# A change to a kernel

A Trainium2 kernel in raw Bass. Each change is traced through the code before it is run; then its result is given, and at the end why.

## The inputs

From the reference program:

~~~python
D_MODEL = 1024
BATCH = 1
SEQ = 512
DEPTH = 2
N_HEADS = D_MODEL // 128
HEAD_DIM = 64
ATTN_W = N_HEADS * 2 * HEAD_DIM
CONV_CH = D_MODEL
CONV_K = 31
D_FF = ((8 * D_MODEL // 3 + 255) // 256) * 256
NUM_BUCKETS = 32
MAX_DISTANCE = 128
Q_BLOCK = 128
N_BRANCH = 2
MIX_IN = 3 * ATTN_W + 2 * CONV_CH + N_BRANCH * D_MODEL
N_MOD = 9
EPS = 1e-6
kernel_name = "hybrid_diffattn_conformer_conv_macaron_adaln"
_drawn_inputs = setup_inputs
def setup_inputs(seed: int = 0) -> dict:
    key = jax.random.key(seed)
    ks = jax.random.split(key, 32)
    def nrm(k, shape, scale):
        return jax.random.normal(k, shape, jnp.float32) * scale
    def gain(k, shape):
        return 1.0 + 0.05 * jax.random.normal(k, shape, jnp.float32)
    L, D = DEPTH, D_MODEL
    return {
        "x": nrm(ks[0], (BATCH, SEQ, D), 1.0),
        "c": nrm(ks[1], (BATCH, D), 1.0),
        "ffn1_norm": gain(ks[2], (L, D)),
        "ffn1_w_in": nrm(ks[3], (L, D, 2 * D_FF), D ** -0.5),
        "ffn1_w_out": nrm(ks[4], (L, D_FF, D), D_FF ** -0.5),
        "mix_norm": gain(ks[5], (L, D)),
        "w_mix_in": nrm(ks[6], (L, D, MIX_IN), D ** -0.5),
        "lambda_q1": nrm(ks[7], (L, HEAD_DIM), 0.1),
        "lambda_k1": nrm(ks[8], (L, HEAD_DIM), 0.1),
        "lambda_q2": nrm(ks[9], (L, HEAD_DIM), 0.1),
        "lambda_k2": nrm(ks[10], (L, HEAD_DIM), 0.1),
        "subln_gain": gain(ks[11], (L, 2 * HEAD_DIM)),
        "w_attn_branch": nrm(ks[12], (L, ATTN_W, D), ATTN_W ** -0.5),
        "conv_dw": nrm(ks[13], (L, CONV_K, CONV_CH), CONV_K ** -0.5),
        "conv_dw_bias": nrm(ks[14], (L, CONV_CH), 0.02),
        "conv_ln_gain": gain(ks[15], (L, CONV_CH)),
        "conv_ln_bias": nrm(ks[16], (L, CONV_CH), 0.02),
        "w_conv_branch": nrm(ks[17], (L, CONV_CH, D), CONV_CH ** -0.5),
        "w_mix_out": nrm(ks[18], (L, D, D), D ** -0.5),
        "ffn2_norm": gain(ks[19], (L, D)),
        "ffn2_w_in": nrm(ks[20], (L, D, 2 * D_FF), D ** -0.5),
        "ffn2_w_out": nrm(ks[21], (L, D_FF, D), D_FF ** -0.5),
        "ada_w": nrm(ks[22], (L, D, N_MOD * D), 0.5 * D ** -0.5),
        "ada_b": nrm(ks[23], (L, N_MOD * D), 0.02),
        "rel_bias": nrm(ks[24], (N_HEADS, NUM_BUCKETS), 0.5),
        "final_norm": gain(ks[25], (D,)),
    }
def setup_inputs(seed=0):
    import zlib
    import numpy as np
    out = dict(_drawn_inputs(seed))
    spreads = {}
    factors = {'ffn1_norm': 5.051,
     'mix_norm': 4.316,
     'lambda_q1': 5.259,
     'lambda_k1': 59.56,
     'lambda_q2': 8.0,
     'lambda_k2': 8.0,
     'subln_gain': 6.356,
     'conv_dw_bias': 8.0,
     'conv_ln_gain': 6.245,
     'conv_ln_bias': 28.801,
     'ffn2_norm': 5.474}
    for name, (base, spread) in spreads.items():
        noise = np.random.default_rng([zlib.crc32(name.encode()), seed]).standard_normal(out[name].shape)
        drawn = base * np.exp(spread * noise) if base else spread * noise
        out[name] = __import__('jax').numpy.asarray(drawn.astype(out[name].dtype))
    for name, factor in factors.items():
        out[name] = (out[name] * factor).astype(out[name].dtype)
    return out
~~~

## The kernel

This version passes the check below. Parts that the changes do not touch are left out, as marked.

~~~python
import math
from contextlib import ExitStack
import numpy as np
import concourse.bass as bass
from concourse import mybir
from concourse.bass import ds
F32 = mybir.dt.float32
F32R = mybir.dt.float32r
ACT = mybir.ActivationFunctionType
ALU = mybir.AluOpType
P = 128
D = 1024
TOK = 512
DEPTH = 2
HEADS = D // 128
HD = 64
CK = 31
PADL = CK - 1
FF = ((8 * D // 3 + 255) // 256) * 256
# ... lines 20 to 23 left out
KT = D // P
FT = FF // P
QB = TOK // P
NMOD = 9
# ... lines 28 to 39 stand in the diff
    out, at = {}, 0
    for name, n in sizes.items():
# ... lines 42 to 44 left out
PAIR0, PAIRS = starts(PH_PAIRS)
USE0, USES = starts(PH_USES)
AUXN = 3 + HEADS + 2
AUX_NORM = (0, 1, AUXN - 1)
# ... lines 49 to 52 left out
UNITS = 3 * KT + HEADS + KT
UNIT_NORM = (0, KT, UNITS - KT)
# ... lines 55 to 60 stand in the diff
PC = PC_ADA + NMOD * KT
DVE_TAPS = CK
# ... lines 63 to 77 left out
def build(nc, a, onehot, out):
    ctx = ExitStack()
    names = {}
    def sem(name):
        if name not in names:
            names[name] = ctx.enter_context(nc.semaphore(name))
        return names[name]
    place = [(nc.sbuf_base + 31) // 32 * 32]
    def at(name, shape, dt, offset=None):
        size = int(np.prod(shape[1:])) * 4
        if offset is None:
            offset = place[0]
            place[0] += (size + 31) // 32 * 32
        assert offset + size <= nc.sbuf_usable_end - 64, name
        return nc.alloc_sbuf_tensor_at(name, shape, dt, offset=offset)
# ... lines 93 to 95 left out
    HHI = at("h_hi", [P, KT, TOK], F32R)
    HLO = at("h_lo", [P, KT, TOK], F32R)
    r0 = place[0]
# ... lines 99 to 102 left out
    SQ = at("squares", [P, TOK], F32)
    SSUM = at("running_sum", [P, TOK], F32)
    RSTD = at("rstd", [P, TOK], F32)
    T = [at(f"scaled{i}", [P, TOK], F32) for i in range(2)]
    F = [at(f"full{i}", [P, TOK], F32) for i in range(2)]
# ... lines 108 to 113 left out
    MR = at("mod_rows", [P, TOK], F32)
    ACCH = at("ada_acc_hi", [P, D], F32R, raw_at)
    ACCL = at("ada_acc_lo", [P, D], F32R, raw_at + 4 * KB)
    SELR = at("row_select_r", [P, 64 + ROWS_MAX - 1], F32R)
    SEL = at("row_select", [P, 64 + ROWS_MAX - 1], F32)
# ... lines 119 to 122 left out
    PT2 = at("params2", [P, 2 * KT], F32)
    CA = at("c_act", [P, KT], F32)
# ... lines 125 to 130 stand in the diff
    root_warm = at("root_warm", [P, 1], F32)
    lam_dot = at("lam_dot", [P, 2 * DEPTH], F32)
# ... lines 133 to 139 left out
    SHI = at("s_hi", [P, FT, TOK], F32R, r0)
    SLO = at("s_lo", [P, FT, TOK], F32R, r0 + FT * TOK * 4)
    AOHI = at("ao_hi", [P, KT, TOK], F32R, r0)
    AOLO = at("ao_lo", [P, KT, TOK], F32R, r0 + 16 * KB)
    C = at("conv", [P, KT, TOK], F32, r0 + 32 * KB)
# ... lines 145 to 151 stand in the diff
    VT = at("v_t", [P, TOK], F32, ph + 4 * KB)
    OT = at("o_t", [P, TOK], F32, mr0)
    V = at("v", [P, QB, P], F32, ph + 6 * KB)
    WT = at("weights_t", [P, QB, TOK], F32, ph + 8 * KB)
    GB = at("gate_b", [P, KT, TOK], F32, ph)
    CLO = at("conv_lo", [P, KT, TOK], F32R, ph + 16 * KB)
    PR = [[at(f"probs{par}_{m}", [P, (3 + par) * P], F32, ph + 16 * KB + par * 3 * KB + m * (3 + par) * 512)
# ... lines 159 to 163 left out
    XS = at("x_rows", [P, QB, D], F32, r0 + 64 * KB)
# ... lines 165 to 174 left out
    CWR = at("tap_rows", [P, DEPTH, D], F32, h0)
    YO = at("y_rows", [P, QB, D], F32, r0)
    bank = [ctx.enter_context(nc.psum_tensor(f"bank{i}", [P, TOK], F32)) for i in range(8)]
    G = bank[0:2]
    S = bank[2:4]
    TP = bank[4:6]
    O = bank[6]
    AUX = bank[7]
    ROW_BANKS = ((O, AUX), (TP[1], TP[0]))
    def flat(t):
        return t[:, :, :].rearrange("p k t -> p (k t)")
    def tile(view, j, width=TOK):
        return view[:, ds(j * width, width)]
# ... lines 188 to 193 stand in the diff
    w_mix = a["w_mix_in"].rearrange("l (k p) f -> p (l k) f", p=P)
    w_ab = a["w_attn_branch"].rearrange("l (k p) f -> p (l k) f", p=P)
# ... lines 196 to 202 left out
    w_used = [sem(f"w_used{s}") for s in range(2)]
    acc_read = [sem(f"acc_read{b}") for b in range(2)]
    @block.sync
    def _(sp):
        def slab(pair, slot, src, n=8):
            sp.wait_ge(w_lo[slot], pair)
            sp.dma_start(raw[slot][:, 0:n, :], src).then_inc(w_raw[slot], 16)
# ... lines 210 to 213 left out
        for l in range(DEPTH):
            rows = [("ffn1_norm", KT), ("mix_norm", KT), ("ffn2_norm", KT), ("conv_dw_bias", KT),
                    ("conv_ln_gain", KT), ("conv_ln_bias", KT), ("subln_gain", 1), ("ada_b", NMOD * KT)]
            r = 0
            for name, n in rows:
# ... lines 219 to 225 stand in the diff
                    p = pair + PAIR0[f"ffn{w + 1}_in"] + i
                    slab(p, 0, cols(w_in[w], l * KT, 8, i * P))
# ... lines 228 to 252 left out
    def _(pool):
# ... lines 254 to 264 left out
        def ada_chunk(layer, m, seq):
            for k in range(KT):
                if k < 4:
                    pool.wait_ge(sem("mod_summed"), seq + 1)
                else:
                    pool.wait_ge(sem("ada_step"), seq * KT + (k - 3))
                pool.dma_start(ada_raw[k % 4][:, :], w_ada[:, ds(layer * KT + k, 1), ds(m * D, D)].rearrange("p o f -> p (o f)"))\
                    .then_inc(sem(f"ada_in{k % 4}"), 16)
# ... lines 273 to 288 stand in the diff
            act.wait_ge(w_raw[slot], (pair + 1) * 16)
            act.wait_ge(w_used[slot], pair)
            act.activation(whi[slot][:, 0:n, :], raw[slot][:, 0:n, :], ACT.Copy).then_inc(w_hi[slot], 1)
        def root(aux, unit, scale=1.0):
            act.activation(root_warm[:, :], eps[:, :], ACT.Sqrt)
            act.wait_ge(sem("aux_ready"), aux + 1)
            act.wait_ge(sem("unit_t"), unit)
            act.activation(RSTD[:, :], AUX[:, :], ACT.Sqrt, bias=eps[:, 0:1], scale=scale).then_inc(sem("aux_read"), 1)
        def unit_split(u, b, first, hi, func, scale, bias):
            act.wait_ge(sem("unit_t"), u + 1)
            act.wait_ge(sem("unit_lo"), u if first else u - 1)
            act.activation(F[b][:, :], T[b][:, :], func, bias=bias, scale=scale).then_inc(sem("unit_f"), 1)
            act.activation(hi, T[b][:, :], func, bias=bias, scale=scale).then_inc(sem("unit_hi"), 1)
# ... lines 302 to 313 stand in the diff
            act.activation(SQ[:, :], tile(X2, j), ACT.Square).then_inc(sem("sq_ready"), 1)
        act.dma_start(PV2[KT:2 * KT, :], a["c"][0, :].rearrange("(r c) -> r c", c=P)).then_inc(sem("rows2_in"), 16)
# ... lines 316 to 331 left out
            act.activation(SQ[:, :], bank[2 + j % 2][:, :], ACT.Square).then_inc(sem("sq_ready"), 1)
# ... lines 333 to 350 left out
            act.wait_ge(sem(f"br_out{i}"), 16 * len(range(i, HEADS, len(BR))))
        act.wait_ge(sem("lam_dots"), 2 * DEPTH)
# ... lines 353 to 368 stand in the diff
                    act.wait_ge(acc_read[0], u)
                    act.activation(T[0][:, :], G[0][:, :], ACT.Tanh, scale=0.5).then_inc(sem("g_tanh"), 1)
                    w_hi_part(p + 1, 1)
                    act.wait_ge(acc_read[1], u + 1)
# ... lines 373 to 385 stand in the diff
                                   TP[i % 2][:, 0:(i + 1) * P].rearrange("p (j t) -> p j t", t=P),
                                   ACT.Copy).then_inc(sem("wt_ready"), 1)
                def head_output(hh):
                    act.wait_ge(sem("o_ready"), hh + 1)
                    act.activation(OT[:, :], O[:, :], ACT.Copy).then_inc(sem("o_copied"), 1)
                    act.activation(SQ[:, :], O[:, :], ACT.Square).then_inc(sem("o_read"), 1)
                def mix(h, first):
                    hh = l * HEADS + h
                    p = l * PAIRS + PAIR0["mix"] + h * 3
                    b = l * USES + USE0["mix"] + h * 3
                    def exps(i):
                        par, si, n = i % 2, hh * 4 + (QB - 1 - i), (i + 1) * P
                        for m in range(2):
                            act.wait_ge(sem("max_done"), si * 2 + (m + 1))
                            act.activation(PR[par][m][:, 0:n], PR[par][m][:, 0:n], ACT.Exp, bias=nmx[:, par, m:m + 1],
                                           scale=-1.0, accum_out=rsum[:, par, m:m + 1]).then_inc(sem("exp_done"), 1)
                    def first_map(i):
                        par, si, n = i % 2, hh * 4 + (QB - 1 - i), (i + 1) * P
# ... lines 404 to 419 stand in the diff
                    if not first:
                        unit_hi(l * UNITS + UNIT_HEAD + h - 1, 0, tile(AOHI2, h - 1))
# ... lines 422 to 473 left out
                with act.Fori(0, KT // 2) as i:
                    for t in range(2):
                        w_hi_part(l * PAIRS + PAIR0["brb"] + i + 1, t)
                        act.wait_ge(sem("merged"), l * KT + i * 2 + (t + 1))
# ... lines 478 to 485 stand in the diff
            act.activation(YO[:, :, j * P:(j + 1) * P], TP[j % 2][:, :].rearrange("p (t c) -> p t c", c=P), ACT.Copy)\
                .then_inc(sem("y_ready"), 1)
        act.wait_ge(sem("bt_in"), 16 * (DEPTH * HEADS + 1))
    @block.vector
    def _(dve):
        def w_lo_part(pair, slot, n=8):
            dve.wait_ge(w_hi[slot], pair + 1)
            dve.tensor_tensor(wlo[slot][:, 0:n, :], raw[slot][:, 0:n, :], whi[slot][:, 0:n, :].bitcast(F32),
                              ALU.subtract).then_inc(w_lo[slot], 1)
        def clear_sum():
            dve.memset(SSUM[:, :], 0.0).then_inc(sem("ssum_clear"), 1)
        def sum_cleared(count):
            dve.wait_ge(sem("ssum_clear"), count)
# ... lines 499 to 503 left out
            dve.wait_ge(sem("unit_hi"), u if first else u - 1)
            dve.tensor_tensor(T[b][:, :], src, RSTD[:, :], ALU.mult).then_inc(sem("unit_t"), 1)
        def unit_gain(u, b, first, src, gain):
            dve.wait_ge(sem("unit_lo"), u if first else u - 1)
            dve.scalar_tensor_tensor(out=T[b][:, :], in0=src, scalar=gain, in1=RSTD[:, :],
                                     op0=ALU.mult, op1=ALU.mult).then_inc(sem("unit_t"), 1)
        def unit_lo(u, b, lo, hi, shift=None):
            dve.wait_ge(sem("unit_hi"), u + 1)
            if shift is None:
                ins = dve.tensor_tensor(lo, T[b][:, :], hi.bitcast(F32), ALU.subtract)
            else:
                ins = dve.scalar_tensor_tensor(out=lo, in0=T[b][:, :], scalar=shift, in1=hi.bitcast(F32),
                                               op0=ALU.add, op1=ALU.subtract)
            ins.then_inc(sem("unit_lo"), 1)
# ... lines 518 to 524 stand in the diff
                if j < KT:
                    unit_gain(u + j, j % 2, j == 0, X[:, j, :], AC[:, k, j:j + 1])
# ... lines 527 to 532 stand in the diff
                                     op0=ALU.mult, op1=ALU.add).then_inc(acc_read[t], 1)
        def add_square(n8, j):
            dve.wait_ge(sem("sq_ready"), n8 + j + 1)
            dve.wait_ge(sem("ssum_add"), n8 + j)
            dve.tensor_tensor(SSUM[:, :], SSUM[:, :], SQ[:, :], ALU.add).then_inc(sem("ssum_add"), 1)
# ... lines 538 to 548 left out
        def chunk_parts(seq):
            dve.wait_ge(sem("ada_step"), (seq + 1) * KT)
            dve.tensor_copy(ACCH[:, :], ACC[:, :]).then_inc(sem("acc_hi"), 1)
            dve.wait_ge(sem("acc_hi"), seq + 1)
            dve.tensor_tensor(ACCL[:, :], ACC[:, :], ACCH[:, :].bitcast(F32), ALU.subtract).then_inc(sem("acc_parts"), 1)
        def mod_rows(turn):
            dve.wait_ge(sem("mod_summed"), turn + 1)
            dve.wait_ge(sem("mod_turned"), turn)
            dve.tensor_copy(MR[0:64, :], O[0:64, :]).then_inc(sem("mod_copied"), 1)
        def mod_columns(layer, hc, rows, turn):
            dve.wait_ge(sem("mod_turned"), turn + 1)
            dve.tensor_tensor(MODC[:, ds(layer * (NMOD * KT) + hc * 4, rows * 4)], O[:, 0:rows * 4],
                              PT[:, ds(layer * PC + PC_ADA + hc * 4, rows * 4)], ALU.add).then_inc(sem("modc_ready"), 1)
        def scale_columns(l, k):
            return dve.scalar_tensor_tensor(out=AC[:, k, :], in0=MODC[:, ds(l * (NMOD * KT) + (3 * k + 1) * KT, KT)],
                                            scalar=1.0, in1=PT[:, ds(l * PC + PC_NORM[k], KT)], op0=ALU.add, op1=ALU.mult)
# ... lines 565 to 574 left out
        acc = ACC0[:, :]
# ... lines 576 to 592 left out
        for l in range(DEPTH):
            for n in range(2):
                dve.tensor_tensor_reduce(LV[:, l, 2 * n, :], LV[:, l, 2 * n, :], LV[:, l, 2 * n + 1, :], 1.0, 0.0,
                                         ALU.mult, ALU.add, lam_dot[:, 2 * l + n:2 * l + n + 1]).then_inc(sem("lam_dots"), 1)
        for l in range(DEPTH):
            dve.wait_ge(sem("ptp_ready"), l + 2)
# ... lines 599 to 606 stand in the diff
            dve.scalar_tensor_tensor(out=nlam[:, l:l + 1], in0=lam_exp[:, 2 * l + 1:2 * l + 2], scalar=lam_init,
                                     in1=lam_exp[:, 2 * l:2 * l + 1], op0=ALU.subtract, op1=ALU.subtract)\
                .then_inc(sem("lam_ready"), 1)
# ... lines 610 to 622 stand in the diff
                    w_lo_part(p + 1, 0)
                    dve.wait_ge(sem("g_tanh"), (l * 2 + w) * FT + i + 1)
                    dve.wait_ge(acc_read[1], u)
# ... lines 626 to 632 left out
                    dve.wait_ge(sem("s_lo"), (l * 2 + w) * FT + i)
                    dve.tensor_tensor(F[0][:, :], G[1][:, :], T[1][:, :], ALU.mult).then_inc(acc_read[1], 1)
                    dve.wait_ge(sem("s_hi"), (l * 2 + w) * FT + i + 1)
                    dve.tensor_tensor(tile(SLO2, i), F[0][:, :], tile(SHI2, i).bitcast(F32), ALU.subtract)\
# ... lines 637 to 660 stand in the diff
                    for m in range(6):
                        p = l * PAIRS + PAIR0[n_out] + i * 3 + m // 2
                        if w == 0:
                            seq = l * NMOD + CHUNK_SEQ[n_out] + i
                            if m == 5:
# ... lines 666 to 692 stand in the diff
                def taps(h, lo, hi):
# ... lines 694 to 717 left out
                def mix(h, first):
# ... lines 719 to 725 left out
                    def scores(i):
                        par, r, n = i % 2, QB - 1 - i, (i + 1) * P
                        si = hh * 4 + r
                        dve.wait_ge(sem("s_ready"), si + 1)
                        dve.wait_ge(sem("t_ready"), si - 1 if r >= 2 else hh * 4)
                        dve.memset(spare[:, 0:1], 0.0)
                        for m in range(2):
                            dve.tensor_tensor_reduce(PR[par][m][:, 0:n], S[m][:, 0:n], BT[:, TOK - n:TOK], 1.0, FAR,
                                                     ALU.add, ALU.min, nmx[:, par, m:m + 1]).then_inc(sem("max_done"), 1)
# ... lines 735 to 741 left out
                    def combine(i):
# ... lines 743 to 746 left out
                        dve.wait_ge(sem("first_scaled"), si + 1)
# ... lines 748 to 757 stand in the diff
                    conv(17, 19)
                    dve.wait_ge(sem("bt_in"), (hh + 1) * 16)
# ... lines 760 to 851 left out
                clear_sum()
# ... lines 853 to 862 stand in the diff
            if j >= 2:
                dve.wait_ge(sem("yt_ready"), j - 1)
            dve.scalar_tensor_tensor(out=T[j % 2][:, :], in0=X[:, j, :], scalar=PT2[:, j:j + 1], in1=RSTD[:, :],
                                     op0=ALU.mult, op1=ALU.mult).then_inc(sem("unit_t"), 1)
    @block.tensor
    def _(pe):
        def slab(pair, slot, acc, hi, lo, k0=0, n=8, first=True, last=True, ready=None, at=()):
            pe.wait_ge(w_hi[slot], pair + 1)
            pe.wait_ge(w_lo[slot], pair + 1)
            for k in range(n):
# ... lines 873 to 876 left out
                wh, wl = whi[slot][:, k, :], wlo[slot][:, k, :]
                pe.matmul(acc, wh, hi[:, k0 + k, :], start=first and k == 0, stop=False)
# ... lines 879 to 888 stand in the diff
                        pe.wait_ge(w_hi[slot], pair + 1)
                        pe.wait_ge(w_lo[slot], pair + 1)
# ... lines 891 to 901 stand in the diff
        def norm_mean(aux, n8):
            pe.wait_ge(sem("ssum_add"), n8)
            mean(aux, SSUM[:, :])
        def mod_sum(turn, src, rows):
            pe.wait_ge(sem("modc_ready"), turn)
            for r in range(rows):
                mm = pe.matmul(O[0:64, :], SEL[:, ROWS_MAX - 1 - r:ROWS_MAX - 1 - r + 64],
                               src[:, r * TOK:(r + 1) * TOK], start=(r == 0), stop=(r == rows - 1))
            mm.then_inc(sem("mod_summed"), 1)
        def mod_sum_parts(turn):
            pe.wait_ge(sem("acc_parts"), turn)
            pe.wait_ge(sem("modc_ready"), turn)
            for r in range(2):
                one = SELR[:, ROWS_MAX - 1 - r:ROWS_MAX - 1 - r + 64]
                pe.matmul(O[0:64, :], one, ACCH[:, r * TOK:(r + 1) * TOK], start=(r == 0), stop=False)
                mm = pe.matmul(O[0:64, :], one, ACCL[:, r * TOK:(r + 1) * TOK], start=False, stop=(r == 1))
            mm.then_inc(sem("mod_summed"), 1)
        def mod_turn(turn, rows):
            pe.wait_ge(sem("mod_copied"), turn + 1)
            for q in range(4):
                mm = pe.matmul(O[:, q:4 * rows:4], MR[0:64, q * P:(q + 1) * P], ident[0:64, 0:rows], start=True, stop=True)
            mm.then_inc(sem("mod_turned"), 1)
# ... lines 924 to 928 left out
                pe.wait_ge(sem("sq_ready"), j - 1)
# ... lines 930 to 937 left out
        for l in range(DEPTH):
            for h in range(HEADS):
                mm = pe.transpose(G[l][:, h * CK:(h + 1) * CK], CWR[0:CK, l, h * P:(h + 1) * P], ident[0:CK, 0:CK])
# ... lines 941 to 954 left out
        pe.wait_ge(sem("ada0_step"), KT)
# ... lines 956 to 966 stand in the diff
                    pe.wait_ge(acc_read[0], u)
# ... lines 968 to 988 stand in the diff
                        t, g = m // 3, m % 3
                        if g == 0:
                            pe.wait_ge(acc_read[t], l * USES + USE0[n_out] + i)
                        k0 = sum(OUTG[:g])
                        pe.wait_ge(sem("s_lo"), (l * 2 + w) * FT + (k0 + OUTG[g]))
                        slab(l * PAIRS + PAIR0[n_out] + i * 3 + m // 2, m % 2, G[t][:, :], SHI, SLO,
                             k0, OUTG[g], g == 0, g == 2,
                             at={2: lambda: mod_sum_parts(seq + 1)} if w == 0 and m == 5 else {})
                    if w == 0:
# ... lines 998 to 1004 stand in the diff
                    if i == 2:
                        pe.wait_ge(sem("v_ready"), hh + 1)
                    elif i < 2:
                        pe.wait_ge(sem("wt_ready"), si - 1)
                    for j in range(i + 1):
                        mm = pe.transpose(TP[i % 2][:, j * P:(j + 1) * P], PR[i % 2][0][:, j * P:(j + 1) * P], ident[:, :])
                    mm.then_inc(sem("t_ready"), 1)
                def values(hh):
                    pe.wait_ge(sem("wt_ready"), hh * 4 + 4)
                    pe.wait_ge(sem("o_read"), hh)
                    for j in range(QB):
                        mm = pe.matmul(O[:, j * P:TOK], V[:, j, :], WT[:, j, j * P:TOK], start=(j == 0), stop=(j == QB - 1))
                    mm.then_inc(sem("o_ready"), 1)
                def head_mean(h):
                    pe.wait_ge(sem("o_read"), l * HEADS + h + 1)
                    mean(l * AUXN + AUX_HEAD + h, SQ[:, :])
                def mix(h, first):
                    hh = l * HEADS + h
                    p = l * PAIRS + PAIR0["mix"] + h * 3
                    b = l * USES + USE0["mix"] + h * 3
                    def scores(i):
                        si, n = hh * 4 + (QB - 1 - i), (i + 1) * P
                        pe.wait_ge(sem("max_done"), si * 2)
                        for m in range(2):
                            mm = pe.matmul(S[m][:, 0:n], QT[m * HD:(m + 1) * HD, i * P:(i + 1) * P],
                                           KTT[m * HD:(m + 1) * HD, 0:n], start=True, stop=True)
                        mm.then_inc(sem("s_ready"), 1)
                    def turn_v():
                        pe.wait_ge(acc_read[0], b + 2)
                        pe.wait_ge(sem("wt_ready"), hh * 4)
                        for j in range(QB):
# ... lines 1036 to 1045 stand in the diff
                        turn_weights(0, hh - 1)
# ... lines 1047 to 1053 stand in the diff
                    turn_v()
                    pe.wait_ge(acc_read[0], b + 2)
                    slab(p + 2, 0, G[0][:, :], HHI, HLO, at={4: lambda: scores(1), 6: lambda: turn_weights(3, hh)})
                    pe.wait_ge(acc_read[1], b + 2)
# ... lines 1058 to 1075 left out
                    pe.wait_ge(sem("unit_lo"), l * UNITS + UNIT_HEAD + HEADS)
# ... lines 1077 to 1085 left out
                             ready=lambda k: pe.wait_ge(sem("unit_lo"), l * UNITS + UNIT_LN + k + 1))
# ... lines 1087 to 1093 left out
            pe.wait_ge(sem("unit_t"), DEPTH * UNITS + j + 1)
# ... lines 1095 to 1120 left out
~~~

## The check

Each version is built for the chip and then run in the instruction-level simulator with its race detector on. The run must end, and the outputs must be finite and agree with the reference within bounds. A version can fail by a data race, a semaphore race, a deadlock, NaN or inf, wrong values, a read of memory that it has not written, or a refusal by the build. The simulator fills memory that was never written with NaN and refuses most reads of bytes that still belong to an earlier tile. The race detector takes semaphore waits and drains, with what follows from them, as order. Queue order serves between TensorE's matmuls and transposes, except in the row-tile case below; on another engine it does not order a compute instruction's write after an earlier compute instruction's read, whatever the distance. It also counts as data races, when nothing orders them, two engines on one PSUM bank and 32-partition quadrant, reads included; two matmuls from different row tiles of one tiling mode into one bank and quadrant; and two Pool instructions in which different Q7 cores both read or both write the same 16 partitions, the cores being counted from each operand's start partition. A wait on an engine's compute instruction covers its earlier compute instructions. Most reads of SBUF or PSUM bytes last written under another tensor's name are refused, padding included.

## Change 1, to the kernel above

~~~diff
--- before.py
+++ after.py
@@ -28,12 +28,13 @@
 CHUNKS_IN = (3, 2)
 CHUNKS_OUT = 4
 CHUNK_SEQ = dict(ffn1_in=0, ffn1_out=3, ffn2_in=7)
-GROUP = 7
-GROUP_STEPS = ((0, 1), (2, 3), (4, 5), (6,), (7,), (), ())
+GROUP = 6
+GROUP_STEPS = ((0, 1), (2, 3), (4, 5), (6, 7), (), ())
+PEELED = 2
 OUT_STEPS = ((0, 1), (2, 3), (4, 5), (6, 7), (), ())
 ROWS_MAX = 4
 OUTG = (8, 8, 6)
-assert sum(OUTG) == FT and DEPTH == 2 and 1 + CHUNKS_IN[0] * GROUP == FT
+assert sum(OUTG) == FT and DEPTH == 2 and PEELED + CHUNKS_IN[0] * GROUP <= FT
 PH_PAIRS = dict(ffn1_in=FT, ffn1_out=12, mix=3 * HEADS, gb=KT // 2, ab=KT // 2, brb=KT // 2, mo=KT // 2, ffn2_in=FT, ffn2_out=12)
 PH_USES = dict(ffn1_in=FT, ffn1_out=KT // 2, mix=3 * HEADS, gb=KT // 2, ab=KT // 2, brb=KT // 2, mo=KT // 2, ffn2_in=FT, ffn2_out=KT // 2)
 def starts(sizes):
@@ -55,6 +56,7 @@
 UNIT_HEAD, UNIT_LN = 2 * KT, 2 * KT + HEADS
 ZERO_FFN1, ZERO_CONV, ZERO_LN, ZERO_MO, ZERO_FFN2, ZEROS = 1, 2, 3, 4, 5, 5
 LN_MEAN, LN_VAR = 2, 4
+SPLIT_AFTER = (1, 3)
 LN_UNITS = {4: (0, 1), 5: (2, 3), 6: (4, 5, 6), 7: (7,)}
 PC_NORM = (0, 8, 16)
 PC_DWB, PC_LNG, PC_LNB, PC_SUB, PC_ADA = 24, 32, 40, 48, 49
@@ -125,6 +127,8 @@
     MODC = at("modulation", [P, DEPTH * NMOD * KT], F32)
     AC = at("norm_scale", [P, 3, KT], F32)
     GC = at("gates", [P, 3, KT], F32)
+    SHP = at("shift_parts", [P, 3, KT, 2], F32R)
+    wshift = at("w_shift", [P, 2], F32)
     CW = at("conv_taps", [P, DEPTH * HEADS, CK], F32)
     spare = at("spare", [P, 1], F32)
     eps = at("eps", [P, 1], F32)
@@ -145,7 +149,7 @@
     CHI = at("conv_hi", [P, KT, TOK], F32R, r0 + 32 * KB)
     GA = at("gate_a", [P, KT, TOK], F32, r0 + 48 * KB)
     MHI = at("merged_hi", [P, KT, TOK], F32R, r0 + 48 * KB)
-    MLO = HLO
+    MLO = at("merged_lo", [P, KT, TOK], F32R, r0)
     ph = r0 + 64 * KB
     QT = at("q_t", [P, TOK], F32, ph)
     KTT = at("k_t", [P, TOK], F32, ph + 2 * KB)
@@ -188,6 +192,7 @@
     X2, C2, GA2, GB2 = flat(X), flat(C), flat(GA), flat(GB)
     SHI2, SLO2, MHI2, MLO2 = flat(SHI), flat(SLO), flat(MHI), flat(MLO)
     AOHI2, AOLO2, CW2 = flat(AOHI), flat(AOLO), flat(CW)
+    HHI2, HLO2 = flat(HHI), flat(HLO)
     BD = nc.dram_tensor("bias_rows", [HEADS + 1, P * (TOK + P)], F32, kind="Internal")
     w_in = [a["ffn1_w_in"].rearrange("l (k p) f -> p (l k) f", p=P), a["ffn2_w_in"].rearrange("l (k p) f -> p (l k) f", p=P)]
     w_out = [a["ffn1_w_out"].rearrange("l (k p) f -> p (l k) f", p=P), a["ffn2_w_out"].rearrange("l (k p) f -> p (l k) f", p=P)]
@@ -219,7 +224,7 @@
                 sp.dma_start(PV[l][r:r + n, :], a[name][l, :].rearrange("(r c) -> r c", c=P)).then_inc(sem("rows_in"), 16)
                 r += n
             assert r == PC
-        with sp.Fori(0, DEPTH) as l:
+        for l in range(DEPTH):
             pair = l * PAIRS
             for w in range(2):
                 with sp.Fori(0, FT) as i:
@@ -273,16 +278,17 @@
         pool.wait_ge(sem("ada0_step"), KT)
         pool.wait_ge(sem("lam_dots"), 2 * DEPTH)
         pool.wait_ge(sem("br_ready"), HEADS)
-        with pool.Fori(0, DEPTH) as l:
+        for l in range(DEPTH):
             with pool.Fori(0, CHUNKS_IN[0]) as g:
                 ada_chunk(l, g + 2, l * NMOD + g)
             with pool.Fori(0, CHUNKS_OUT) as g:
                 ada_chunk(l, g + (2 + CHUNKS_IN[0]), l * NMOD + CHUNK_SEQ["ffn1_out"] + g)
-            with pool.Fori(0, CHUNKS_IN[1]) as g:
-                pool.wait_ge(acc_read[1], l * USES + USE0["mo"])
-                ada_chunk(1, g, l * NMOD + CHUNK_SEQ["ffn2_in"] + g)
+            if l + 1 < DEPTH:
+                with pool.Fori(0, CHUNKS_IN[1]) as g:
+                    pool.wait_ge(acc_read[1], l * USES + USE0["mo"])
+                    ada_chunk(l + 1, g, l * NMOD + CHUNK_SEQ["ffn2_in"] + g)
         for i in range(4):
-            pool.wait_ge(sem(f"ada_in{i}"), DEPTH * NMOD * (KT // 4) * 16)
+            pool.wait_ge(sem(f"ada_in{i}"), (DEPTH * NMOD - CHUNKS_IN[1]) * (KT // 4) * 16)
     @block.scalar
     def _(act):
         def w_hi_part(pair, slot, n=8):
@@ -302,12 +308,16 @@
         def unit_hi(u, b, hi, bias=0.0):
             act.wait_ge(sem("unit_t"), u + 1)
             act.activation(hi, T[b][:, :], ACT.Identity, bias=bias).then_inc(sem("unit_hi"), 1)
-        def norm_units(l, k):
+        def norm_units(l, k, pair):
             root(l * AUXN + AUX_NORM[k], l * UNITS + UNIT_NORM[k])
-            act.wait_ge(sem("ac_ready"), l * 3 + (k + 1))
             for j in range(KT):
                 unit_hi(l * UNITS + UNIT_NORM[k] + j, j % 2, HHI[:, j, :],
                         MODC[:, ds(l * (NMOD * KT) + 3 * k * KT + j, 1)])
+                if j in SPLIT_AFTER:
+                    w_hi_part(pair + 1, SPLIT_AFTER.index(j))
+        def plain_hi(n, j):
+            act.wait_ge(sem("ac_ready"), n + 1)
+            act.activation(tile(HHI2, j), tile(X2, j), ACT.Copy, scale=AC[:, n % 3, ds(j, 1)]).then_inc(sem("plain_hi"), 1)
         def square_x(bank_use, t, n8, j):
             act.wait_ge(acc_read[t], bank_use + 1)
             act.wait_ge(sem("ssum_add"), n8 + j)
@@ -353,16 +363,22 @@
         act.activation(lam_exp[:, :], lam_dot[:, :], ACT.Exp).then_inc(sem("lam_exps"), 1)
         for s in range(2):
             w_hi_part(0, s)
+        for j in range(KT):
+            plain_hi(0, j)
         def load_bias_tile(h):
             src = BD[ds(h, 1), :]
             src = bass.AP(src.tensor, src.offset + (P - 1), [[TOK + P - 1, P], [1, TOK]])
             act.dma_start(BT[:, :], src).then_inc(sem("bt_in"), 16)
         load_bias_tile(0)
-        with act.Fori(0, DEPTH) as l:
+        for l in range(DEPTH):
             for w in range(2):
                 n_in, n_out = f"ffn{w + 1}_in", f"ffn{w + 1}_out"
-                norm_units(l, 2 * w)
-                with act.Fori(0, FT) as i:
+                norm_units(l, 2 * w, l * PAIRS + PAIR0[n_in])
+                act.wait_ge(sem("first_gate"), l * 2 + w + 1)
+                act.activation(T[0][:, :], F[1][:, :], ACT.Tanh, scale=0.5).then_inc(sem("g_tanh"), 1)
+                act.wait_ge(sem("first_s"), l * 2 + w + 1)
+                act.activation(SHI[:, 0, :], F[0][:, :], ACT.Copy).then_inc(sem("s_hi"), 1)
+                with act.Fori(1, FT) as i:
                     p = l * PAIRS + PAIR0[n_in] + i
                     u = l * USES + USE0[n_in] + i
                     w_hi_part(p + 1, 0)
@@ -373,13 +389,15 @@
                     act.activation(tile(SHI2, i), F[0][:, :], ACT.Copy).then_inc(sem("s_hi"), 1)
                 with act.Fori(0, KT // 2) as i:
                     for m in range(6):
+                        if m % 3 == 2:
+                            square_x(l * USES + USE0[n_out] + i, m // 3, (l * 3 + 1 + 2 * w) * KT, i * 2 + m // 3)
                         w_hi_part(l * PAIRS + PAIR0[n_out] + i * 3 + m // 2 + 1, m % 2,
                                   OUTG[(m + 2) % 3] if m < 4 else 8)
-                        if m % 3 == 2:
-                            square_x(l * USES + USE0[n_out] + i, m // 3, (l * 3 + 1 + 2 * w) * KT, i * 2 + m // 3)
+                        if m % 3 == 2 and l * 3 + 1 + 2 * w < DEPTH * 3:
+                            plain_hi(l * 3 + 1 + 2 * w, i * 2 + m // 3)
                 if w == 1:
                     continue
-                norm_units(l, 1)
+                norm_units(l, 1, l * PAIRS + PAIR0["mix"])
                 def weights(i, hh):
                     act.wait_ge(sem("t_ready"), hh * 4 + (QB - i))
                     act.activation(WT[:, 0:i + 1, i * P:(i + 1) * P],
@@ -404,16 +422,19 @@
                         act.wait_ge(sem("inv_ready"), si + 1)
                         act.activation(PR[par][0][:, 0:n], PR[par][0][:, 0:n], ACT.Copy,
                                        scale=rinv[:, par, 0:1]).then_inc(sem("first_scaled"), 1)
-                    if not first:
+                    if first:
+                        act.wait_ge(sem("shift_read"), 2 * (l * 3 + 2))
+                        act.activation(QT[:, :], F[1][:, :], ACT.Identity, bias=wshift[:, 0:1], scale=-HD ** -0.5)\
+                            .then_inc(sem("first_qk"), 1)
+                        act.activation(KTT[:, :], SQ[:, :], ACT.Identity, bias=wshift[:, 1:2]).then_inc(sem("first_qk"), 1)
+                    else:
                         weights(1, hh - 1)
-                    w_hi_part(p + 1, 0)
-                    act.activation(QT[:, :], G[0][:, :], ACT.Copy, scale=-HD ** -0.5).then_inc(acc_read[0], 1)
-                    if not first:
+                        w_hi_part(p + 1, 0)
+                        act.activation(QT[:, :], G[0][:, :], ACT.Copy, scale=-HD ** -0.5).then_inc(acc_read[0], 1)
                         weights(0, hh - 1)
                         head_output(hh - 1)
-                    w_hi_part(p + 1, 1)
-                    act.activation(KTT[:, :], G[1][:, :], ACT.Copy).then_inc(acc_read[1], 1)
-                    if not first:
+                        w_hi_part(p + 1, 1)
+                        act.activation(KTT[:, :], G[1][:, :], ACT.Copy).then_inc(acc_read[1], 1)
                         root(l * AUXN + AUX_HEAD + h - 1, l * UNITS + UNIT_HEAD + h - 1, float(D // P))
                     w_hi_part(p + 2, 0)
                     act.activation(VT[:, :], G[0][:, :], ACT.Copy).then_inc(acc_read[0], 1)
@@ -478,8 +499,9 @@
                         act.activation(tile(MHI2, i * 2 + t), F[t][:, :], ACT.Copy).then_inc(sem("m_hi"), 1)
                 with act.Fori(0, KT // 2) as i:
                     for t in range(2):
+                        square_x(l * USES + USE0["mo"] + i, t, (l * 3 + 2) * KT, i * 2 + t)
                         w_hi_part(l * PAIRS + PAIR0["mo"] + i + 1, t)
-                        square_x(l * USES + USE0["mo"] + i, t, (l * 3 + 2) * KT, i * 2 + t)
+                        plain_hi(l * 3 + 2, i * 2 + t)
         root(DEPTH * AUXN, DEPTH * UNITS)
         for j in range(KT):
             act.wait_ge(sem("yt_ready"), j + 1)
@@ -518,7 +540,7 @@
         def unit_rest(u, b, lo, hi):
             dve.wait_ge(sem("unit_hi"), u + 1)
             dve.tensor_tensor(lo, F[b][:, :], hi.bitcast(F32), ALU.subtract).then_inc(sem("unit_lo"), 1)
-        def norm_units(l, k):
+        def norm_units(l, k, pair, rows):
             reciprocal(l * AUXN + AUX_NORM[k], l * RSN + RS_NORM[k])
             u = l * UNITS + UNIT_NORM[k]
             for j in range(KT + 1):
@@ -527,6 +549,24 @@
                 if j:
                     unit_lo(u + (j - 1), (j - 1) % 2, HLO[:, j - 1, :], HHI[:, j - 1, :],
                             MODC[:, ds(l * (NMOD * KT) + (3 * k * KT + j - 1), 1)])
+                if j - 1 in SPLIT_AFTER:
+                    t = SPLIT_AFTER.index(j - 1)
+                    w_lo_part(pair + 1, t)
+                    dve.wait_ge(w_used[t], pair + 1)
+                    dve.tensor_tensor((F[1], SQ)[t][:, :], G[t][:, :], RSTD[:, :], ALU.mult).then_inc(acc_read[t], 1)
+            for t in range(2):
+                dve.tensor_scalar(wshift[:, t:t + 1], S[t][:, 0:1], S[t][:, 1:2], rows[t], ALU.add, ALU.mult)\
+                    .then_inc(sem("shift_read"), 1)
+        def shift_columns(l, k):
+            n = l * 3 + k
+            sh = MODC[:, l * (NMOD * KT) + 3 * k * KT:l * (NMOD * KT) + (3 * k + 1) * KT]
+            dve.tensor_copy(SHP[:, k, :, 0], sh).then_inc(sem("shift_parts"), 1)
+            dve.wait_ge(sem("shift_parts"), 2 * n + 1)
+            dve.tensor_tensor(SHP[:, k, :, 1], sh, SHP[:, k, :, 0].bitcast(F32), ALU.subtract).then_inc(sem("shift_parts"), 1)
+        def plain_lo(n, j):
+            dve.wait_ge(sem("plain_hi"), n * KT + j + 1)
+            dve.scalar_tensor_tensor(out=tile(HLO2, j), in0=tile(X2, j), scalar=AC[:, n % 3, ds(j, 1)],
+                                     in1=tile(HHI2, j).bitcast(F32), op0=ALU.mult, op1=ALU.subtract).then_inc(sem("plain_lo"), 1)
         def update_x(pair, slot, bank_use, t, k, j):
             dve.wait_ge(w_used[slot], pair + 1)
             dve.scalar_tensor_tensor(out=tile(X2, j), in0=G[t][:, :], scalar=GC[:, k, ds(j, 1)], in1=tile(X2, j),
@@ -599,8 +639,14 @@
             dve.tensor_copy(PT[:, l * PC:(l + 1) * PC], TP[l][:, 0:PC]).then_inc(sem("pt_ready"), 1)
         mod_rows(0)
         mod_columns(0, 0, 4, 0)
+        dve.wait_ge(sem("modc_ready"), 1)
+        scale_columns(0, 0).then_inc(sem("ac_ready"), 1)
+        shift_columns(0, 0)
+        dve.wait_ge(sem("ac_ready"), 1)
         for s in range(2):
             w_lo_part(0, s)
+        for j in range(KT):
+            plain_lo(0, j)
         dve.wait_ge(sem("lam_exps"), 1)
         for l in range(DEPTH):
             lam_init = 0.8 - 0.6 * math.exp(-0.3 * l)
@@ -610,13 +656,22 @@
             dve.tensor_scalar(subg[:, l:l + 1], PT[:, l * PC + PC_SUB:l * PC + PC_SUB + 1], 1.0 - lam_init, None,
                               ALU.mult).then_inc(sem("lam_ready"), 1)
         dve.wait_ge(sem("lam_ready"), 2 * DEPTH)
-        with dve.Fori(0, DEPTH) as l:
+        for l in range(DEPTH):
             for w in range(2):
                 n_in, n_out = f"ffn{w + 1}_in", f"ffn{w + 1}_out"
-                if w == 0:
-                    dve.wait_ge(sem("modc_ready"), l * NMOD + 1)
-                    scale_columns(l, 0).then_inc(sem("ac_ready"), 1)
-                norm_units(l, 2 * w)
+                norm_units(l, 2 * w, l * PAIRS + PAIR0[n_in], (1.0, 1.0))
+                f = l * 2 + w
+                dve.wait_ge(sem("shift_read"), 2 * (l * 3 + 2 * w + 1))
+                dve.tensor_scalar(F[1][:, :], F[1][:, :], wshift[:, 0:1], None, ALU.add).then_inc(sem("first_gate"), 1)
+                dve.wait_ge(sem("first_gate"), f + 1)
+                dve.wait_ge(sem("g_tanh"), f * FT + 1)
+                dve.scalar_tensor_tensor(out=T[1][:, :], in0=T[0][:, :], scalar=1.0, in1=F[1][:, :],
+                                         op0=ALU.add, op1=ALU.mult).then_inc(sem("first_t"), 1)
+                dve.wait_ge(sem("first_t"), f + 1)
+                dve.scalar_tensor_tensor(out=F[0][:, :], in0=SQ[:, :], scalar=wshift[:, 1:2], in1=T[1][:, :],
+                                         op0=ALU.add, op1=ALU.mult).then_inc(sem("first_s"), 1)
+                dve.wait_ge(sem("s_hi"), f * FT + 1)
+                dve.tensor_tensor(SLO[:, 0, :], F[0][:, :], SHI[:, 0, :].bitcast(F32), ALU.subtract).then_inc(sem("s_lo"), 1)
                 def ffn_tile(i, seq=0, steps=()):
                     p = l * PAIRS + PAIR0[n_in] + i
                     u = l * USES + USE0[n_in] + i
@@ -637,24 +692,32 @@
                         .then_inc(sem("s_lo"), 1)
                     for k in steps[1:]:
                         ada_step(seq, k)
-                ffn_tile(0)
-                with dve.Fori(0, CHUNKS_IN[w]) as g:
-                    seq = l * NMOD + CHUNK_SEQ[n_in] + g
-                    for r in range(GROUP):
-                        if r == 6:
-                            mod_rows(seq + 1)
-                        ffn_tile(g * GROUP + (r + 1), seq, GROUP_STEPS[r])
-                        if r == 4:
-                            chunk_parts(seq)
-                        if r == 6:
-                            mod_columns(1 if w else l, g * 2 + (0 if w else 4), 2, seq + 1)
-                if w:
-                    with dve.Fori(1 + CHUNKS_IN[w] * GROUP, FT) as i:
-                        ffn_tile(i)
+                for i in range(1, PEELED):
+                    ffn_tile(i)
+                chunks = CHUNKS_IN[w] if w == 0 or l + 1 < DEPTH else 0
+                if chunks:
+                    with dve.Fori(0, chunks) as g:
+                        seq = l * NMOD + CHUNK_SEQ[n_in] + g
+                        for r in range(GROUP):
+                            if r == 5:
+                                mod_rows(seq + 1)
+                            ffn_tile(g * GROUP + (r + PEELED), seq, GROUP_STEPS[r])
+                            if r == 3:
+                                chunk_parts(seq)
+                            if r == 5:
+                                mod_columns(l + w, g * 2 + (0 if w else 4), 2, seq + 1)
+                with dve.Fori(PEELED + chunks * GROUP, FT) as i:
+                    ffn_tile(i)
+                if w and chunks:
+                    dve.wait_ge(sem("modc_ready"), (l + 1) * NMOD + 1)
+                    scale_columns(l + 1, 0).then_inc(sem("ac_ready"), 1)
+                    shift_columns(l + 1, 0)
+                    dve.wait_ge(sem("ac_ready"), l * 3 + 4)
                 if w == 0:
                     dve.wait_ge(sem("modc_ready"), l * NMOD + CHUNKS_IN[0] + 1)
                     scale_columns(l, 1)
                     gate_columns(l, 0).then_inc(sem("ac_ready"), 1)
+                    shift_columns(l, 1)
                     dve.wait_ge(sem("ac_ready"), l * 3 + 2)
                 clear_sum()
                 with dve.Fori(0, KT // 2) as i:
@@ -666,27 +729,30 @@
                                 mod_rows(seq + 1)
                             for k in OUT_STEPS[m][:1]:
                                 ada_step(seq, k)
+                        if m % 3 == 2:
+                            t = m // 3
+                            update_x(p, m % 2, l * USES + USE0[n_out] + i, t, 2 * w, i * 2 + t)
+                            sum_cleared(l * ZEROS + 1 + (ZERO_FFN2 if w else ZERO_FFN1))
+                            add_square((l * 3 + 1 + 2 * w) * KT, i * 2 + t)
                         w_lo_part(p + 1, m % 2, OUTG[(m + 2) % 3] if m < 4 else 8)
+                        if m % 3 == 2 and l * 3 + 1 + 2 * w < DEPTH * 3:
+                            plain_lo(l * 3 + 1 + 2 * w, i * 2 + m // 3)
                         if w == 0:
                             for k in OUT_STEPS[m][1:]:
                                 ada_step(seq, k)
                             if m == 3:
                                 chunk_parts(seq)
-                        if m % 3 == 2:
-                            t = m // 3
-                            update_x(p, m % 2, l * USES + USE0[n_out] + i, t, 2 * w, i * 2 + t)
-                            sum_cleared(l * ZEROS + 1 + (ZERO_FFN2 if w else ZERO_FFN1))
-                            add_square((l * 3 + 1 + 2 * w) * KT, i * 2 + t)
                     if w == 0:
                         mod_columns(l, i * 2 + (4 + 2 * CHUNKS_IN[0]), 2, seq + 1)
                 if w == 1:
                     continue
+                norm_units(l, 1, l * PAIRS + PAIR0["mix"], (-HD ** -0.5, 1.0))
                 dve.wait_ge(sem("modc_ready"), l * NMOD + CHUNKS_IN[0] + CHUNKS_OUT + 1)
                 scale_columns(l, 2)
                 for k in (1, 2):
                     g = gate_columns(l, k)
                 g.then_inc(sem("ac_ready"), 1)
-                norm_units(l, 1)
+                shift_columns(l, 2)
                 clear_sum()
                 dve.memset(Z[:, 0:PADL], 0.0).then_inc(sem("z_pad"), 1)
                 dve.wait_ge(sem("z_pad"), l + 1)
@@ -748,10 +814,11 @@
                         dve.scalar_tensor_tensor(out=p0, in0=p1, scalar=rlam[:, par:par + 1], in1=p0,
                                                  op0=ALU.mult, op1=ALU.add).then_inc(sem("w_ready"), 1)
                     conv(0, 8)
-                    w_lo_part(p + 1, 0)
+                    if not first:
+                        w_lo_part(p + 1, 0)
                     conv(8, 17)
-                    w_lo_part(p + 1, 1)
                     if not first:
+                        w_lo_part(p + 1, 1)
                         reciprocal(l * AUXN + AUX_HEAD + h - 1, l * RSN + RS_HEAD + h - 1)
                         unit_gain(uh, 0, True, OT[:, :], subg[:, ds(l, 1)])
                     w_lo_part(p + 2, 0)
@@ -853,10 +920,11 @@
                 with dve.Fori(0, KT // 2) as i:
                     for t in range(2):
                         p = l * PAIRS + PAIR0["mo"] + i
-                        w_lo_part(p + 1, t)
                         update_x(p, t, l * USES + USE0["mo"] + i, t, 1, i * 2 + t)
                         sum_cleared(l * ZEROS + 1 + ZERO_MO)
                         add_square((l * 3 + 2) * KT, i * 2 + t)
+                        w_lo_part(p + 1, t)
+                        plain_lo(l * 3 + 2, i * 2 + t)
         reciprocal(DEPTH * AUXN, DEPTH * RSN)
         for j in range(KT):
             dve.wait_ge(sem("unit_lo"), DEPTH * UNITS)
@@ -879,10 +947,12 @@
                 pe.matmul(acc, wh, lo[:, k0 + k, :], start=False, stop=False)
                 mm = pe.matmul(acc, wl, hi[:, k0 + k, :], start=False, stop=last and k == n - 1)
             mm.then_inc(w_used[slot], 1)
-        def two_slabs(pair, hi, lo, ready):
+        def two_slabs(pair, ready, shift=None, at={}):
             lag = 4
             for k in range(KT + lag):
-                for slot, n in ((0, k), (1, k - lag)):
+                if k in at:
+                    at[k]()
+                for slot, n in ((1, k - lag), (0, k)):
                     if not 0 <= n < KT:
                         continue
                     if n == 0:
@@ -891,11 +961,24 @@
                     if slot == 0:
                         ready(n)
                     wh, wl, acc = whi[slot][:, n, :], wlo[slot][:, n, :], G[slot][:, :]
-                    pe.matmul(acc, wh, hi[:, n, :], start=n == 0, stop=False)
-                    pe.matmul(acc, wh, lo[:, n, :], start=False, stop=False)
-                    mm = pe.matmul(acc, wl, hi[:, n, :], start=False, stop=n == KT - 1)
+                    pe.matmul(acc, wh, HHI[:, n, :], start=n == 0, stop=False)
+                    pe.matmul(acc, wh, HLO[:, n, :], start=False, stop=False)
+                    if shift is not None:
+                        pe.matmul(S[slot][:, 0:2], wh, SHP[:, shift, n, :], start=n == 0, stop=False)
+                        pe.matmul(S[slot][:, 0:2], wl, SHP[:, shift, n, :], start=False, stop=n == KT - 1)
+                    mm = pe.matmul(acc, wl, HHI[:, n, :], start=False, stop=n == KT - 1)
                     if n == KT - 1:
                         mm.then_inc(w_used[slot], 1)
+        def entry(l, k, name):
+            n = l * 3 + k
+            for t in range(2):
+                pe.wait_ge(acc_read[t], l * USES + USE0[name])
+            pe.wait_ge(sem("shift_parts"), 2 * (n + 1))
+            two_slabs(l * PAIRS + PAIR0[name], lambda j: pe.wait_ge(sem("plain_lo"), n * KT + j + 1), k,
+                      {3: lambda: norm_mean(l * AUXN + AUX_NORM[k], (n + 1) * KT if n else KT)})
+            for t in range(2):
+                pe.wait_ge(acc_read[t], l * USES + USE0[name] + 1)
+            two_slabs(l * PAIRS + PAIR0[name] + 1, lambda j: pe.wait_ge(sem("unit_lo"), l * UNITS + UNIT_NORM[k] + j + 1))
         def mean(aux, src):
             pe.wait_ge(sem("aux_read"), aux)
             pe.matmul(AUX[:, :], invd[:, :], src, start=True, stop=True).then_inc(sem("aux_ready"), 1)
@@ -956,11 +1039,11 @@
         mod_sum(0, ACC0, 4)
         mod_turn(0, 4)
         pe.wait_ge(sem("selr"), 1)
-        with pe.Fori(0, DEPTH) as l:
+        pe.wait_ge(sem("sq_ready"), KT)
+        for l in range(DEPTH):
             pe.wait_ge(sem("o_read"), l * HEADS)
             for w in range(2):
                 n_in, n_out = f"ffn{w + 1}_in", f"ffn{w + 1}_out"
-                norm_mean(l * AUXN + AUX_NORM[2 * w], (l * 3 + 2 * w + 1) * KT)
                 def ffn_tile(i):
                     p = l * PAIRS + PAIR0[n_in] + i
                     u = l * USES + USE0[n_in] + i
@@ -968,21 +1051,19 @@
                     slab(p, 0, G[0][:, :], HHI, HLO)
                     pe.wait_ge(acc_read[1], u)
                     slab(p, 1, G[1][:, :], HHI, HLO)
-                for b in range(2):
-                    pe.wait_ge(acc_read[b], l * USES + USE0[n_in])
-                two_slabs(l * PAIRS + PAIR0[n_in], HHI, HLO,
-                          lambda k: pe.wait_ge(sem("unit_lo"), l * UNITS + UNIT_NORM[2 * w] + k + 1))
-                with pe.Fori(0, CHUNKS_IN[w]) as g:
-                    seq = l * NMOD + CHUNK_SEQ[n_in] + g
-                    for r in range(GROUP):
-                        ffn_tile(g * GROUP + (r + 1))
-                        if r == 5:
-                            mod_sum_parts(seq + 1)
-                        if r == 6:
-                            mod_turn(seq + 1, 2)
-                if w == 1:
-                    with pe.Fori(1 + CHUNKS_IN[w] * GROUP, FT) as i:
-                        ffn_tile(i)
+                entry(l, 2 * w, n_in)
+                chunks = CHUNKS_IN[w] if w == 0 or l + 1 < DEPTH else 0
+                if chunks:
+                    with pe.Fori(0, chunks) as g:
+                        seq = l * NMOD + CHUNK_SEQ[n_in] + g
+                        for r in range(GROUP):
+                            ffn_tile(g * GROUP + (r + PEELED))
+                            if r == 4:
+                                mod_sum_parts(seq + 1)
+                            if r == 5:
+                                mod_turn(seq + 1, 2)
+                with pe.Fori(PEELED + chunks * GROUP, FT) as i:
+                    ffn_tile(i)
                 with pe.Fori(0, KT // 2) as i:
                     seq = l * NMOD + CHUNK_SEQ[n_out] + i if w == 0 else None
                     for m in range(6):
@@ -998,7 +1079,6 @@
                         mod_turn(seq + 1, 2)
                 if w == 1:
                     continue
-                norm_mean(l * AUXN + AUX_NORM[1], (l * 3 + 2) * KT)
                 def turn_weights(i, hh):
                     si = hh * 4 + (QB - 1 - i)
                     pe.wait_ge(sem("w_ready"), si + 1)
@@ -1036,10 +1116,17 @@
                             mm = pe.transpose(TP[0][:, j * P:(j + 1) * P], VT[:, j * P:(j + 1) * P], ident[:, :])
                         mm.then_inc(sem("vtp_ready"), 1)
                     if first:
-                        for t in range(2):
-                            pe.wait_ge(acc_read[t], b)
-                        two_slabs(p, HHI, HLO,
-                                  lambda k: pe.wait_ge(sem("unit_lo"), l * UNITS + UNIT_NORM[1] + k + 1))
+                        entry(l, 1, "mix")
+                        pe.wait_ge(sem("shift_read"), 2 * (l * 3 + 2))
+                        pe.wait_ge(sem("first_qk"), 2 * (l + 1))
+                        scores(3)
+                        turn_v()
+                        pe.wait_ge(acc_read[0], b + 2)
+                        slab(p + 2, 0, G[0][:, :], HHI, HLO, at={3: lambda: scores(2), 6: lambda: scores(1)})
+                        turn_weights(3, hh)
+                        pe.wait_ge(acc_read[1], b + 2)
+                        slab(p + 2, 1, G[1][:, :], HHI, HLO, at={4: lambda: scores(0), 6: lambda: turn_weights(2, hh)})
+                        return
                     else:
                         pe.wait_ge(acc_read[0], b)
                         slab(p, 0, G[0][:, :], HHI, HLO, at={4: lambda: turn_weights(1, hh - 1)})
@@ -1047,7 +1134,7 @@
                         pe.wait_ge(acc_read[1], b)
                         slab(p, 1, G[1][:, :], HHI, HLO, at={4: lambda: values(hh - 1)})
                     pe.wait_ge(acc_read[0], b + 1)
-                    slab(p + 1, 0, G[0][:, :], HHI, HLO, at={} if first else {3: lambda: head_mean(h - 1)})
+                    slab(p + 1, 0, G[0][:, :], HHI, HLO, at={3: lambda: head_mean(h - 1)})
                     pe.wait_ge(acc_read[1], b + 1)
                     slab(p + 1, 1, G[1][:, :], HHI, HLO, at={4: lambda: scores(3)})
                     scores(2)
~~~

### Trace

1. Hunks in order.
- Constants: GROUP 6, PEELED 2, chunk steps finish by r=3.
- SPLIT_AFTER=(1,3).
- New SHP (192 B per partition) and wshift (8 B).
- MLO moves from HLO to r0.
- HHI2 and HLO2 flat views.
- sp and pool loop over l in Python; pool drops the layer-1 ffn2 chunks.
- ACT: norm_units takes a pair and splits weights in mid-loop; plain_hi is new; the first FFN tile is done apart; in the out loops square_x comes first and plain_hi follows; head 0 takes QT and KTT from F[1] and SQ.
- DVE: norm_units scales G[t] by RSTD and forms wshift from S[t]; shift_columns and plain_lo are new; reordering.
- PE: two_slabs reads HHI and HLO directly, slot 1 ahead of slot 0, and writes S[slot][:, 0:2]; entry is new; norm_mean sits inside it at k=3.

2. Tile counts. Tiles 0 and 1 come from the two `two_slabs` calls. With three chunks, tiles 2 to 19 come from groups and `Fori(20, 22)` ends. With two chunks the tail is 14 to 21, and with none 2 to 21. DVE starts its own `ffn_tile` at 1 and handles tile 0 inline. Counts agree.

3. Does the chunk total match? Layer 0 has 3+4+2=9 chunks and layer 1 has 7, so 16. The pool's final wait is (18-2)*2*16, which is 16 chunks at two loads per buffer. Layer 1's seq starts at 9, after 7 and 8. In a group, chunk_parts at r=3 follows steps 6 and 7; PE sums after tile r=4; DVE's mod_rows at r=5 follows its own r=4 tile, so PE's tile r=5 is not held by it. Closed.

4. Are modulation columns ready when read? For n=0, `dve.wait_ge(sem("modc_ready"), 1)` stands first. For k=1, chunks 2 to 4 give modc_ready l*9+4, which is the wait. For k=2 the wait is l*9+8, after chunks 5 to 8. For the next layer it is 10, after turns 8 and 9. shift_parts grows by 2 per n in order 0, 1, 2, 3; DVE waits 2n+1 and PE waits 2(n+1). ac_ready reaches n+1 in that order too, and plain_lo follows plain_hi, which waited on it.

5. Is the MLO move safe? MLO takes r0 to r0+16 KB, the bytes of AOHI. PE reads AOHI in `ab`, before `brb` by the phase order of PH_PAIRS; MLO's writer lines are left out. The move frees HLO for plain_lo during `mo`. No fault is visible.

6. New operands. S[t] columns 0 and 1 are summed by tensor_scalar with one PSUM tensor input and a PSUM pointer scalar. The Trainium skill's PSUM page limits VectorE to one PSUM tensor input and does not count pointer scalars, so this is legal. The four matmul products wh·hi, wh·lo, wl·hi and wl·lo add up to the full shift term. start at n==0 clears only the bank S[slot], not G[slot], so the interleaved groups stay apart.

7. Does DVE read G[t] in time? `dve.wait_ge(w_used[t], pair + 1)` precedes the multiply, which increments acc_read[t]; PE waits for USE0+1 before the second call. shift_read gates the readers of wshift. In mix, VT waits through w_hi_part(p+2, 0) on w_used[0] of p+1, so acc_read[0] increments are ordered. Closed.

8. Are HHI and HLO safe while the plain values are replaced by normalized ones? The first two_slabs reads the plain HHI; norm_units then writes normalized values into the same HHI. By hand for the first call:
- k=0,1,2: slot 0 reads HHI[0], HHI[1], HHI[2].
- k=3: `at[3]` runs norm_mean, which increments aux_ready; then slot 0 reads HHI[3].
- k=4: slot 1 reads HHI[0] and HLO[0], then slot 0 reads HHI[4].
- k=5: slot 1 reads HHI[1] and HLO[1].
- k=7: slot 1 reads index 3, then slot 0 finishes with index 7 and increments w_used[0].
- k=11: slot 1 finishes with index 7 and increments w_used[1].

9. The ACT side. root waits `aux_ready` at aux+1 and `unit_t` at the old count, then increments aux_read. DVE's reciprocal follows, and unit_gain(u, 0, True, ...) waits only unit_lo at u before writing T[0] and incrementing unit_t. ACT's `unit_hi` waits unit_t at u+1 and writes HHI[:, 0, :]. The first w_hi_part, which waits w_used[0], comes only after j=1. So units 0 and 1 are written with nothing but aux_ready behind them.

10. Does aux_ready cover slot 1's reads? It is attached to the mean matmul before k=3's reads. A wait on it covers PE's earlier instructions, which are slot 0's indices 0 to 2 only. Slot 1's read of HHI[0] is issued at k=4, after the mean. ACT's wait therefore says nothing about it.

11. Could another path order it? reciprocal's body is left out, but the diff does not alter it and its arguments carry only aux and rs counts, no pair. unit_hi, root, unit_gain and unit_lo are all printed; none names w_used. For j=2 and 3 the wait on w_used[0] (k=7, after slot 1 index 3) covers their slot-1 reads, and for j=4 on the wait on w_used[1] covers all. That leaves exactly j=0 and j=1 bare.

12. The same holds for HLO: unit_lo on DVE waits unit_hi and writes HLO[:, 0, :], while PE's `pe.matmul(acc, wh, HLO[:, n, :], ...)` for slot 1 n=0 has no order with it. DVE's first w_used wait comes after unit_lo of index 1. The overview page says engines run in parallel and synchronise only through semaphores, so elapsed time between mean and unit 0 is no order.

13. Could the run stop sooner? Layer 0's entry waits acc_read at 0, shift_parts 2 and plain_lo 1 onward, all fed before the loop; norm_mean needs ssum_add 8 from the startup squares. PE's first call waits on no unit value, so no cycle forms. The pe wait on sq_ready at KT orders the startup reads of bank[2] and bank[3] before the S writes. No earlier stop is seen.

14. Weighing. Counters, legality and deadlock close on the printed lines. The certain fault is step 10: ACT rewrites HHI[:, 0, :] and HHI[:, 1, :], and DVE rewrites HLO there, unordered with slot 1's reads at k=4 and 5, in the very first entry and in each later one. Timing might keep the values right, but the race detector goes by semaphores. The forecast is a data race in SBUF.

Verdict before the run: it fails with a data race (chance of passing: 5 in 100).

### Result

The version failed with a data race.

~~~text
RaceCondition: Single-core race (core 0)
WRITE(h_hi_50) without proper synchronization with prior op READ(h_hi_50) which is PE instruction #102, but this WRITE is only synchronized with PE instructions through #92.
Prior Instruction I-6530 :  PE Matmult out=[dt.float32@bank1_set:[[512, 128], [1, 512]]] in=[dt.float32r@h_hi_50_set:[[4096, 128], [1, 512]], dt.float32r@w_lo1_57_set:[[1024, 128], [1, 128]]] start_tensor_calc=False stop_tensor_calc=False tile_size=(128, 128) tile_position=(0, 0) 
Current Instruction I-1290 : ACT Activation wait:S[unit_t]>=1 out=[dt.float32r@h_hi_50_set:[[4096, 128], [1, 512]]] in=[dt.float32@scaled0_61_set:[[512, 128], [1, 512]], dt.float32@modulation_81_set:[[144, 128], [1, 1]], 1, 0] func=ActivationFunctionType.Identity  update:S[unit_hi]++1
Prior Instruction Traceback:
  File
~~~

## Trying a fix

Steps 8 to 12 found it: PE #92 is the mean, and #102, five matmuls each for slots 0 and 1 later, is slot 1's `wl` read of `HHI[:, 0, :]`. The mean must follow slot 1's indices 0 and 1, so it moves to k=6.

~~~diff
--- before.py
+++ after.py
@@ -976,5 +976,5 @@
             pe.wait_ge(sem("shift_parts"), 2 * (n + 1))
             two_slabs(l * PAIRS + PAIR0[name], lambda j: pe.wait_ge(sem("plain_lo"), n * KT + j + 1), k,
-                      {3: lambda: norm_mean(l * AUXN + AUX_NORM[k], (n + 1) * KT if n else KT)})
+                      {6: lambda: norm_mean(l * AUXN + AUX_NORM[k], (n + 1) * KT if n else KT)})
             for t in range(2):
                 pe.wait_ge(acc_read[t], l * USES + USE0[name] + 1)
~~~

At k=6 `aux_ready` covers slot 1's indices 0 and 1, for ACT directly and for DVE through `unit_hi`. Indices 2 and 3 stay behind `w_used[0]`, later ones behind `w_used[1]`. All three entries per layer share the line. The mean still needs no unit value, so no cycle forms. The risk is a second fault later in the run, in left-out lines or head 0's new order; none shows on the printed lines. Chance of passing: 84 in 100.

The patched version passed the check.

The run confirms that moving the mean to k=6 orders the rewrites; layout, counts and order held as well, though the patched version was not run on a chip. The patch cures the fault and keeps the change. It gives up part of an overlap: `root` now also waits for slot 0's indices 3 to 5, besides slot 1's 0 and 1. "The mean must follow" is too strong: the unit writes must, and a wait in ACT for `w_used[0]` at `pair + 1` ahead of its first `unit_hi` would order them with the mean left at k=3.

## Why change 1 failed

The rule comes from the check: semaphore waits and what follows from them order two engines, and a wait on an engine's compute instruction covers its earlier compute instructions. Before the change `norm_mean` stood in front of `two_slabs`, which read normalized tiles alone, each after its `unit_lo`; no reader of older tiles was still to come.

On a chip the Trainium skill's overview calls unsynchronised access a real hazard. Whether PE would lag enough to read overwritten tiles is not run.

The trace in hindsight. Step 10 decided it, building on the turn table of step 8, and step 11 rightly left exactly j=0 and j=1 bare.

Step 12's second fault, on `HLO`, is closed in the patched version by the same move: DVE's `unit_lo` waits for `unit_hi`, which follows the later `aux_ready`.

Step 5 rested on left-out `ab` and merge lines, and step 11 partly on the left-out `reciprocal`. The message bears step 11 out for tile 0, whose write is the one that waits for `unit_t` at 1. The patched version keeps step 5's `MLO` move, so the check raises no objection to it.

To carry over. When a buffer is rewritten in place while another engine still reads it, check for each tile that the writer's waits cover the last read of the old contents. A semaphore raised part-way through the reads covers only those issued before it.
